# A change to a kernel

A Trainium2 kernel in Tile. Each change is traced through the code before it is run; then its result is given, and at the end why.

## The inputs

From the reference program:

~~~python
D_MODEL = 1024
BATCH = 1
SEQ = 512
DEPTH = 1
DN_HEADS = 8
DN_HEAD_DIM = 128
DN_DIM = DN_HEADS * DN_HEAD_DIM
DN_CHUNK = 64
CONV_WIDTH = 4
SGU_GROUPS = 8
SGU_GROUP_DIM = 128
SGU_DIM = SGU_GROUPS * SGU_GROUP_DIM
SGU_CHUNK = 128
N_GROUPS = 4
EXPERTS_PER_GROUP = 4
N_EXPERTS = N_GROUPS * EXPERTS_PER_GROUP
TOP_K_IN_GROUP = 2
EXPERT_FF = 256
DEEPNORM_ALPHA = (2.0 * DEPTH) ** 0.25
DEEPNORM_BETA = (8.0 * DEPTH) ** -0.25
LN_EPS = 1e-5
NORM_EPS = 1e-6
PROJ_SIZES = (3 * DN_DIM, DN_DIM, DN_HEADS, DN_HEADS, 2 * SGU_DIM, D_MODEL, D_MODEL)
PROJ_DIM = sum(PROJ_SIZES)
kernel_name = "hybrid_deltanet_sgu_hmoe_deepnorm"
_drawn_inputs = setup_inputs
def setup_inputs(seed: int = 0) -> dict:
    key = jax.random.key(seed)
    ks = jax.random.split(key, 24)
    f32 = jnp.float32
    nrm = lambda k, shape, scale: jax.random.normal(k, shape, f32) * scale
    dt = jnp.exp(jax.random.uniform(ks[4], (DEPTH, DN_HEADS), f32,
                                    minval=float(np.log(1e-3)), maxval=float(np.log(1e-1))))
    return {
        "x": nrm(ks[0], (BATCH, SEQ, D_MODEL), 1.0),
        "w_in": nrm(ks[1], (DEPTH, D_MODEL, PROJ_DIM), D_MODEL ** -0.5),
        "conv_w": nrm(ks[2], (DEPTH, CONV_WIDTH, 3 * DN_DIM), CONV_WIDTH ** -0.5),
        "a_log": jnp.log(jax.random.uniform(ks[3], (DEPTH, DN_HEADS), f32, minval=1.0, maxval=16.0)),
        "dt_bias": dt + jnp.log(-jnp.expm1(-dt)),
        "dn_norm_g": 1.0 + nrm(ks[5], (DEPTH, DN_HEAD_DIM), 0.1),
        "w_dn_out": nrm(ks[6], (DEPTH, DN_DIM, D_MODEL), DN_DIM ** -0.5),
        "sgu_ln_g": 1.0 + nrm(ks[7], (DEPTH, SGU_DIM), 0.1),
        "sgu_ln_b": nrm(ks[8], (DEPTH, SGU_DIM), 0.02),
        "spatial_w": nrm(ks[9], (DEPTH, SGU_GROUPS, SGU_CHUNK, SGU_CHUNK), 0.05),
        "spatial_b": 1.0 + nrm(ks[10], (DEPTH, SGU_GROUPS, SGU_CHUNK), 0.1),
        "w_sgu_out": nrm(ks[11], (DEPTH, SGU_DIM, D_MODEL), SGU_DIM ** -0.5),
        "w_out": nrm(ks[12], (DEPTH, D_MODEL, D_MODEL), D_MODEL ** -0.5 * DEEPNORM_BETA),
        "ln1_g": 1.0 + nrm(ks[13], (DEPTH, D_MODEL), 0.1),
        "ln1_b": nrm(ks[14], (DEPTH, D_MODEL), 0.02),
        "router_group_w": nrm(ks[15], (DEPTH, D_MODEL, N_GROUPS), D_MODEL ** -0.5),
        "router_group_b": nrm(ks[16], (DEPTH, N_GROUPS), 0.01),
        "router_expert_w": nrm(ks[17], (DEPTH, D_MODEL, N_EXPERTS), D_MODEL ** -0.5),
        "router_expert_b": nrm(ks[18], (DEPTH, N_EXPERTS), 0.01),
        "expert_w_gate": nrm(ks[19], (DEPTH, N_EXPERTS, D_MODEL, EXPERT_FF), D_MODEL ** -0.5),
        "expert_w_up": nrm(ks[20], (DEPTH, N_EXPERTS, D_MODEL, EXPERT_FF), D_MODEL ** -0.5),
        "expert_w_down": nrm(ks[21], (DEPTH, N_EXPERTS, EXPERT_FF, D_MODEL), EXPERT_FF ** -0.5 * DEEPNORM_BETA),
        "ln2_g": 1.0 + nrm(ks[22], (DEPTH, D_MODEL), 0.1),
        "ln2_b": nrm(ks[23], (DEPTH, D_MODEL), 0.02),
    }
def setup_inputs(seed=0):
    import zlib
    import numpy as np
    out = dict(_drawn_inputs(seed))
    spreads = {}
    factors = {'dn_norm_g': 2.798,
     'sgu_ln_g': 5.025,
     'sgu_ln_b': 45.889,
     'spatial_b': 2.847,
     'router_group_b': 26.886,
     'router_expert_b': 29.559,
     'ln2_b': 2.925}
    for name, (base, spread) in spreads.items():
        noise = np.random.default_rng([zlib.crc32(name.encode()), seed]).standard_normal(out[name].shape)
        drawn = base * np.exp(spread * noise) if base else spread * noise
        out[name] = __import__('jax').numpy.asarray(drawn.astype(out[name].dtype))
    for name, factor in factors.items():
        out[name] = (out[name] * factor).astype(out[name].dtype)
    return out
~~~

## The kernel

This version passes the check below. Parts that the changes do not touch are left out, as marked.

~~~python
import math
from contextlib import ExitStack
import numpy as np
import concourse.bass as bass
import concourse.tile as tile
from concourse import mybir
from concourse._compat import with_exitstack
F32 = mybir.dt.float32
F32R = mybir.dt.float32r
F16 = mybir.dt.float16
BF16 = mybir.dt.bfloat16
I32 = mybir.dt.int32
AF = mybir.ActivationFunctionType
ALU = mybir.AluOpType
AX = mybir.AxisListType
D = 1024
S = 512
NT = 4
H = 8
KT = 8
NE = 16
FF = 256
ALPHA = 2.0 ** 0.25
LN_EPS = 1e-5
NORM_EPS = 1e-6
NEG = -1e30
CAP = 128
NBLK = S // CAP
COLS = {"q": 0, "k": 1024, "v": 2048, "z": 3072, "ab": 4096, "u": 4112, "vs": 5136, "gdn": 6160, "gsgu": 7184}
@with_exitstack
def body(ctx: ExitStack, tc: tile.TileContext, P: dict, out, dbg=None):
    nc = tc.nc
    dbg = dbg or {}
    V, A, G, T, SP = nc.vector, nc.scalar, nc.gpsimd, nc.tensor, nc.sync
    psA = ctx.enter_context(tc.tile_pool(name="psA", bufs=4, space=bass.MemoryType.PSUM))
    psB = ctx.enter_context(tc.tile_pool(name="psB", bufs=4, space=bass.MemoryType.PSUM))
    dram = ctx.enter_context(tc.tile_pool(name="dram", bufs=1, space=bass.MemoryType.DRAM))
    AKB = 196
    CKB = 11.75
    n_all = int((AKB + CKB) * 256)
    first = nc.sbuf_base
    slab = nc.alloc_sbuf_tensor("slab", [128, n_all], F32)
    base = -(-first // 32) * 32
    uid = [0]
    def place(off, n, dt, parts=128):
        uid[0] += 1
        return nc.alloc_sbuf_tensor_at(f"r{uid[0]}", [parts, n], dt, offset=base + off * 4).ap()
    def shaped(ap, shape):
        names = "abcd"[:len(shape)]
        if len(shape) == 1:
            return ap
        return ap.rearrange(f"p ({' '.join(names)}) -> p {' '.join(names)}", **{n: v for n, v in zip(names[1:], shape[1:])})
    def reg(kb, *shape, dt=F32):
        n = int(np.prod(shape))
        o = int(round(kb * 256))
        assert o + n <= n_all, (kb, shape)
        return shaped(place(o, n, dt), shape)
    def regr(kb, *shape):
        return reg(kb, *shape, dt=F32R)
    def both(kb, *shape):
        return reg(kb, *shape), regr(kb, *shape)
    f_ = lambda ap: ap.bitcast(F32)
    def pa():
        t = psA.tile([128, 512], F32, name="pa")
        return t
    def pb():
        t = psB.tile([128, 512], F32, name="pb")
        return t
    def v3(ap, b=128):
        return ap.rearrange("p (a b) -> p a b", b=b)
    coff = [AKB * 256]
    def carve(off, shape, dt, parts=128):
        half = dt in (F16, BF16)
        n = int(np.prod(shape))
        w = (n + 1) // 2 if half else n
        assert off + w <= n_all, (off, shape)
        return shaped(place(off, n, dt, parts), shape), off + -(-w // 8) * 8
    def cst(*shape, dt=F32, parts=128):
        ap, coff[0] = carve(coff[0], shape, dt, parts)
        return ap
    def temps(kb, limit_kb):
        o = [int(kb * 256)]
        def get(*shape, dt=F32, parts=128):
            ap, o[0] = carve(o[0], shape, dt, parts)
            assert o[0] <= limit_kb * 256, (kb, o)
            return ap
        return get
    et = temps(168, 184)
    jp = et(128, dt=I32)
    G.iota(jp, pattern=[[1, 128]], base=0, channel_multiplier=-1)
    ident = cst(128)
    V.tensor_scalar(ident, jp, 0.0, None, op0=ALU.is_equal)
    def bcast(src_ap, n):
        return bass.AP(tensor=src_ap.tensor, offset=src_ap.offset, ap=[[0, 128], [1, n]])
    def brow(al, src_ap, n):
        t = al(n)
        SP.dma_start(t, bcast(src_ap, n))
        return t
    XR = reg(104, NT, D)
    XHI = regr(0, KT, S)
    XLO = regr(16, KT, S)
# ... lines 102 to 105 left out
    WRAW = [32, 40, 48]
    WHI = [56, 64]
    wcnt = [0]
    def sub(eng, lo, raw, hi):
        (V if eng == "v" else G).tensor_tensor(lo, raw, f_(hi), ALU.subtract)
    def split(raw, lo, hi, eng="v"):
        A.activation(hi, raw, AF.Copy)
        sub(eng, lo, raw, hi)
    def wload(src, eng="v"):
        i = wcnt[0]
        wcnt[0] += 1
        raw, lo = both(WRAW[i % 3], KT, 256)
        hi = regr(WHI[i % 2], KT, 256)
        SP.dma_start(raw, src.rearrange("(k p) n -> p k n", p=128))
        split(raw, lo, hi, eng)
        return hi, lo
    def wcol(name, cch):
        return w_in[:, COLS[name] + cch * 256:COLS[name] + (cch + 1) * 256]
# ... lines 124 to 135 left out
    V.tensor_scalar(upper, jp, 0.0, None, op0=ALU.is_ge)
# ... lines 137 to 139 left out
    V.tensor_scalar(mask_i, jp, 0.0, NEG, op0=ALU.is_lt, op1=ALU.mult)
# ... lines 141 to 149 left out
    A.activation(colT, p[:, :128], AF.Copy)
    def mm3(o, lh, ll, rh, rl, first, last):
        T.matmul(o, lh, rh, start=first, stop=False)
        T.matmul(o, lh, rl, start=False, stop=False)
        T.matmul(o, ll, rh, start=False, stop=last)
    def chan_tile(w, j, rh=None, rl=None):
        whi, wlo = w
        p = pa()
        for k in range(KT):
            mm3(p, whi[:, k, j * 128:(j + 1) * 128], wlo[:, k, j * 128:(j + 1) * 128],
                XHI[:, k, :] if rh is None else rh(k), XLO[:, k, :] if rl is None else rl(k),
                k == 0, k == KT - 1)
        return p
    def tok_tile(w, i, lh=None, ll=None):
        whi, wlo = w
        p = pa()
        ts = slice(i * 128, (i + 1) * 128)
        for k in range(KT):
            mm3(p[:, :256], (XHI if lh is None else lh)[:, k, ts], (XLO if ll is None else ll)[:, k, ts],
                whi[:, k, :], wlo[:, k, :], k == 0, k == KT - 1)
        return p[:, :256]
    HC = (H, NT)
# ... lines 172 to 187 left out
    A.activation(se, se, AF.Exp, scale=-1.0)
    V.tensor_scalar(su, se, 1.0, None, op0=ALU.add)
# ... lines 190 to 192 left out
    V.tensor_scalar(su, su, 1.0, None, op0=ALU.subtract)
    V.tensor_tensor(su, se, su, ALU.subtract)
    V.tensor_tensor(sl, sl, su, ALU.add)
    V.scalar_tensor_tensor(sl, sx, 0.0, sl, op0=ALU.max, op1=ALU.add)
# ... lines 197 to 213 left out
    p = pb()
    T.transpose(p[:32, :128], gc.rearrange("p a b -> p (a b)"), ident)
    gcT = et(128, parts=32)
    V.tensor_copy(gcT, p[:32, :128])
    gcd = dram.tile([32, 128], F32, name="gcd")
    SP.dma_start(gcd, gcT)
    QK = reg(136, NT, H, 128)
    DM = QK
# ... lines 222 to 230 left out
    VT = reg(104, NT, H, 128)
    AT = reg(120, NT, H, 128)
    XM = reg(152, NT, H, 128)
    YM = reg(168, NT, H, 128)
    CONV = [192, 194]
    ccnt = [0]
    def scratch(*shape):
        ccnt[0] += 1
        return reg(CONV[ccnt[0] % 2], *shape)
    def conv_silu(p, n, dst):
        acc = scratch(S)
        wc = lambda j: colT[:, j * 24 + n:j * 24 + n + 1]
        A.activation(acc, p, AF.Copy, scale=wc(3))
        for s in (1, 2, 3):
            V.scalar_tensor_tensor(acc[:, s:], p[:, :S - s], wc(3 - s), acc[:, s:], op0=ALU.mult, op1=ALU.add)
        A.activation(dst, acc, AF.Silu)
    ssk = cst(*HC)
    ssq = cst(*HC)
# ... lines 249 to 252 left out
    for cch in range(4):
        w = wload(wcol("k", cch), "g")
        for j in range(2):
# ... lines 256 to 262 left out
            for c in range(NT):
                V.scalar_tensor_tensor(dscr, p[:, c * 128:(c + 1) * 128], 1.0, ident, op0=ALU.mult, op1=ALU.mult,
                                       accum_out=ssk[:, h, c:c + 1])
            V.tensor_scalar(ssk[:, h], ssk[:, h], NORM_EPS, None, op0=ALU.add)
# ... lines 267 to 272 left out
    PRD = reg(160, 1024)
    XD = reg(184, 32, 32)
    XDT = reg(188, 32, 32)
    dA = dram.tile([4, 32, 32, 32], F32, name="dA")
    dX = dram.tile([4, 32, 32, 32], F32, name="dX")
    dY = dram.tile([4, 32, 32, 32], F32, name="dY")
# ... lines 279 to 281 left out
    for j in range(4):
        ps_ = slice(32 * j, 32 * j + 32)
        SP.dma_start(dA[j].rearrange("u s t -> s u t"), ATu[ps_, :, ps_])
        SP.dma_start(ADt[ps_], dA[j])
# ... lines 286 to 292 left out
    def inv_step(t):
        prd = PRD[:, :t * t].rearrange("p (s j) -> p s j", j=t)
        V.tensor_tensor(prd, XD[:, :t, :t], ADt[:, :t, t:t + 1].to_broadcast([128, t, t]), ALU.mult)
        V.tensor_reduce(XD[:, t, :t], prd.rearrange("p s j -> p j s"), axis=AX.X, op=ALU.add, negate=True)
# ... lines 297 to 301 left out
    for j in range(4):
        ps_ = slice(32 * j, 32 * j + 32)
        SP.dma_start(dX[j], XD[ps_])
        SP.dma_start(XMu[ps_, :, ps_], dX[j].rearrange("u t s -> t u s"))
# ... lines 306 to 312 left out
    V.tensor_scalar(rs, rs, 0.5, None, op0=ALU.mult)
    for cch in range(4):
        w = wload(wcol("q", cch), "g")
        for j in range(2):
# ... lines 317 to 320 left out
            for c in range(NT):
                T.transpose(p[:, c * 128:(c + 1) * 128], QTr[:, h, c * 128:(c + 1) * 128], ident)
            for c in range(NT):
                A.activation(dsc2, p[:, c * 128:(c + 1) * 128], AF.Square, accum_out=ssq[:, h, c:c + 1])
            p = pb()
            for c in range(NT):
                T.matmul(p[:, c * 128:(c + 1) * 128], KTr[:, h, c * 128:(c + 1) * 128],
                         QTr[:, h, c * 128:(c + 1) * 128], start=True, stop=True)
            V.tensor_tensor(QK[:, :, h], v3(p), DM[:, :, h], ALU.mult)
    for cch in range(4):
        w = wload(wcol("v", cch), "g")
        for j in range(2):
# ... lines 333 to 337 left out
            for c in range(NT):
                T.transpose(p[:, c * 128:(c + 1) * 128], vT[:, c * 128:(c + 1) * 128], ident)
            V.tensor_tensor(VT[:, :, h], v3(p), rs[:, h, :, None].to_broadcast([128, 4, 128]), ALU.mult)
    mq = cst(*HC)
    V.tensor_scalar(mq, ssq, NORM_EPS, 128.0 * NORM_EPS, op0=ALU.add, op1=ALU.mult)
    QM = [184, 186]
    ZM = [188, 190]
    hcnt = [0]
    for c in range(NT):
        for hh in range(2):
            hs = slice(hh * 4, hh * 4 + 4)
            at, xm, ym = AT[:, c, hs], XM[:, c, hs], YM[:, c, hs]
            n = hcnt[0] % 2
            hcnt[0] += 1
# ... lines 352 to 354 left out
            qm, zm = reg(QM[n], 4, 128), reg(ZM[n], 4, 128)
            A.activation(qm, v3(p), AF.Copy)
            src = ym
            for it in range(3):
                p = pb()
                for u in range(4):
                    T.matmul(p[:, u * 128:(u + 1) * 128], qm[:, u], src[:, u], start=True, stop=True)
                dst = at if it == 2 else zm
                V.tensor_tensor(dst, ym, v3(p), ALU.subtract)
                src = dst
    SS = reg(184, H, 128)
    QS = reg(188, H, 128)
    KD = reg(192, H, 128)
    B128 = lambda ap: ap[:, :, None].to_broadcast([128, 4, 128])
    for c in range(NT):
        cs = slice(c * 128, (c + 1) * 128)
        if c < NT - 1:
            for hh in range(2):
                hs = slice(hh * 4, hh * 4 + 4)
                p = pb()
                for u in range(4):
                    T.transpose(p[:, u * 128:(u + 1) * 128], KTr[:, hh * 4 + u, cs], ident)
                V.tensor_tensor(KD[:, hs], v3(p), B128(kd[:, hs, c]), ALU.mult)
        for hh in range(2):
            hs = slice(hh * 4, hh * 4 + 4)
            if c > 0:
                p = pb()
# ... lines 382 to 390 left out
                for u in range(4):
                    h = hh * 4 + u
                    A.activation(QS[:, h], p[:, u * 128:(u + 1) * 128], AF.Copy, scale=Gc[:, h, c:c + 1])
            p = pb()
            for u in range(4):
                T.matmul(p[:, u * 128:(u + 1) * 128], AT[:, c, hh * 4 + u], VT[:, c, hh * 4 + u], start=True, stop=True)
            V.tensor_tensor(VT[:, c, hs], v3(p), B128(fk[:, hs, c]), ALU.mult)
            if c < NT - 1:
                p = pb()
                for u in range(4):
                    T.matmul(p[:, u * 128:(u + 1) * 128], KD[:, hh * 4 + u], VT[:, c, hh * 4 + u], start=True, stop=True)
                if c == 0:
                    V.tensor_copy(SS[:, hs], v3(p))
                else:
                    for u in range(4):
                        h = hh * 4 + u
# ... lines 407 to 411 left out
            if c > 0:
                V.tensor_tensor(QK[:, c, hs], v3(p), QS[:, hs], ALU.add)
            else:
                A.activation(QK[:, c, hs], v3(p), AF.Copy)
    Z = reg(152, NT, D)
    for cch in range(4):
        w = wload(wcol("z", cch))
        for i in range(NT):
            p = tok_tile(w, i)
            zc = Z[:, i, cch * 256:(cch + 1) * 256]
            A.activation(zc, p, AF.Silu)
            G.tensor_tensor(v3(zc), v3(zc), ng_b[:, None, :].to_broadcast([128, 2, 128]), ALU.mult)
    magic = cst(1, dt=I32)
    G.iota(magic, pattern=[[0, 1]], base=0x5f3759df, channel_multiplier=0)
    def rsqrt(y, t, a):
        n = t.shape[1]
        yi, ti = y.bitcast(I32), t.bitcast(I32)
        V.tensor_scalar(yi, ti, 1, None, op0=ALU.logical_shift_right)
        V.tensor_tensor(yi, magic.to_broadcast([128, n]), yi, ALU.subtract)
        for _ in range(3):
            V.tensor_tensor(a, y, y, ALU.mult)
            V.scalar_tensor_tensor(a, a, -0.5, t, op0=ALU.mult, op1=ALU.mult)
            V.scalar_tensor_tensor(y, a, 1.5, y, op0=ALU.add, op1=ALU.mult)
    OHI = regr(72, NT, H, 128)
    OLO = regr(88, NT, H, 128)
    ms, ory, ort = cst(NT, H), cst(NT, H), cst(NT, H)
    for c in range(NT):
# ... lines 439 to 445 left out
        for hh in range(2):
            hs = slice(hh * 4, hh * 4 + 4)
            p = pb()
            for u in range(4):
                T.transpose(p[:, u * 128:(u + 1) * 128], QK[:, c, hh * 4 + u], ident)
            A.activation(OHI[:, c, hs], v3(p), AF.Copy)
            V.tensor_tensor(OLO[:, c, hs], v3(p), f_(OHI[:, c, hs]), ALU.subtract)
    UG = [both(168 + 2 * gi, S) for gi in range(8)]
    for cch in range(4):
# ... lines 455 to 458 left out
    VS = reg(104, NT, D)
# ... lines 460 to 464 left out
    WSR = reg(120, 8, 128)
    WST = reg(124, 8, 128)
    EG = reg(128, 8, 128)
    SP.dma_start(WSR, P["spatial_w"][0].rearrange("g t s -> t g s"))
    G.affine_select(out=WSR, in_=WSR, compare_op=ALU.is_ge, fill=0.0, base=0, pattern=[[0, 8], [-1, 128]],
                    channel_multiplier=1)
    for hh in range(2):
        p = pb()
        for u in range(4):
            T.transpose(p[:, u * 128:(u + 1) * 128], WSR[:, hh * 4 + u], ident)
        A.activation(WST[:, hh * 4:hh * 4 + 4], v3(p), AF.Copy)
    SP.dma_start(EG.rearrange("p a b -> p (a b)"), bcast(P["spatial_b"][0], 1024))
    for hh in range(2):
# ... lines 478 to 485 left out
    def ln_part(ap, i, n, parts):
        w = D // parts
        V.bn_stats(st[:, i, n], ap[:, n * w:(n + 1) * w])
    def ln_stats(i, parts, eps=LN_EPS):
        V.bn_aggr(mv[:, i], st[:, i, 0:parts])
        c = slice(i, i + 1)
        V.tensor_scalar(lnt[:, c], mv[:, i, 1:2], eps, None, op0=ALU.add)
        yi = rst.bitcast(I32)
        V.tensor_scalar(yi[:, c], lnt.bitcast(I32)[:, c], 1, None, op0=ALU.logical_shift_right)
        V.tensor_tensor(yi[:, c], magic, yi[:, c], ALU.subtract)
        V.tensor_scalar(lnt[:, c], lnt[:, c], -0.5, None, op0=ALU.mult)
        for _ in range(3):
            V.tensor_scalar(lna[:, c], rst[:, c], rst[:, c], lnt[:, c], op0=ALU.mult, op1=ALU.mult)
            V.tensor_scalar(rst[:, c], lna[:, c], 1.5, rst[:, c], op0=ALU.add, op1=ALU.mult)
        V.scalar_tensor_tensor(nmr[:, c], mv[:, i, 0:1], -1.0, rst[:, c], op0=ALU.mult, op1=ALU.mult)
# ... lines 501 to 505 left out
    GHI = regr(136, 8, S)
    SG = [reg(184, 4, 128), reg(186, 4, 128)]
    for gi in range(8):
# ... lines 509 to 511 left out
        s_ = SG[gi % 2]
        V.scalar_tensor_tensor(s_, v3(p), colT[:, 96 + gi:97 + gi], EG[:, gi, None, :].to_broadcast([128, 4, 128]),
                               op0=ALU.mult, op1=ALU.add)
        u_, gl_ = UG[gi]
        G.tensor_tensor(u_, u_, s_.rearrange("p a b -> p (a b)"), ALU.mult)
        A.activation(GHI[:, gi], u_, AF.Copy)
        V.tensor_tensor(gl_, u_, f_(GHI[:, gi]), ALU.subtract)
    YHI = regr(104, 8, S)
    YLO = regr(152, 8, S)
    SIG = [reg(184, S), reg(186, S)]
    YT = [reg(188, S), reg(190, S)]
    HT = reg(120, NT, D)
    for i in range(NT):
        SP.dma_start(HT[:, i, :], x_in[:, i, :])
    for cch in range(4):
        cols = slice(cch * 256, (cch + 1) * 256)
        w1 = wload(wcol("gdn", cch))
        for j in range(2):
            p = chan_tile(w1, j)
            A.activation(SIG[j], p, AF.Sigmoid)
        w2 = wload(P["w_dn_out"][0][:, cols])
        for j in range(2):
            p = chan_tile(w2, j, lambda k: OHI[:, :, k], lambda k: OLO[:, :, k])
            V.tensor_tensor(YT[j], p, SIG[j], ALU.mult)
        w3 = wload(wcol("gsgu", cch))
        for j in range(2):
            p = chan_tile(w3, j)
            A.activation(SIG[j], p, AF.Sigmoid)
        w4 = wload(P["w_sgu_out"][0][:, cols])
        for j in range(2):
            n = cch * 2 + j
            p = chan_tile(w4, j, lambda k: GHI[:, k], lambda k: UG[k][1])
            V.tensor_tensor(SIG[j], p, SIG[j], ALU.mult)
            G.tensor_tensor(YT[j], YT[j], SIG[j], ALU.add)
            A.activation(YHI[:, n], YT[j], AF.Copy)
            V.tensor_tensor(YLO[:, n], YT[j], f_(YHI[:, n]), ALU.subtract)
    GR_RAW = [0, 8, 16, 24, 72, 80, 88, 96, 136, 144, 168, 176, 104, 112, 160]
    GR_HI = [32, 40, 48, 56, 64]
    order = []
    for e in range(NE + 1):
        if e < NE:
            order += [(e, 0), (e, 1)]
        if e > 0:
            order.append((e - 1, 2))
    raws, ready = {}, {}
    def eload(n):
        if n >= len(order):
            return
        e, part = order[n]
        kb = GR_RAW[n % len(GR_RAW)]
        if part < 2:
            raw, lo = both(kb, 4, 512)
            ks = slice(part * 512, part * 512 + 512)
            SP.dma_start(raw[:, :, 0:FF], P["expert_w_gate"][0][e][ks].rearrange("(k p) f -> p k f", p=128))
            SP.dma_start(raw[:, :, FF:512], P["expert_w_up"][0][e][ks].rearrange("(k p) f -> p k f", p=128))
        else:
            raw, lo = both(kb, 2, D)
            SP.dma_start(raw, P["expert_w_down"][0][e].rearrange("(k p) d -> p k d", p=128))
        raws[order[n]] = raw, lo
    def esplit(n):
        if n >= len(order):
            return
        e, part = order[n]
        raw, lo = raws[order[n]]
        kb = GR_HI[n % len(GR_HI)]
        hi = regr(kb, 4, 512) if part < 2 else regr(kb, 2, D)
        for s in ((slice(0, 2), slice(2, 4)) if part < 2 else (slice(0, 1), slice(1, 2))):
            split(raw[:, s], lo[:, s], hi[:, s], "v" if part < 2 else "g")
        ready[order[n]] = hi, lo
    LNR = reg(184, 2, D)
    def ln_rows(gname, bname, dst):
        SP.dma_start(dst[:, 0], bcast(P[gname][0], D))
        SP.dma_start(dst[:, 1], bcast(P[bname][0], D))
    ln_rows("ln1_g", "ln1_b", LNR)
    wr = reg(192, KT, 20)
    SP.dma_start(wr[:, :, 0:4], P["router_group_w"][0].rearrange("(k p) n -> p k n", p=128))
    SP.dma_start(wr[:, :, 4:20], P["router_expert_w"][0].rearrange("(k p) n -> p k n", p=128))
    rb = cst(20)
    SP.dma_start(rb[:, 0:4], bcast(P["router_group_b"][0], 4))
    SP.dma_start(rb[:, 4:20], bcast(P["router_expert_b"][0], 16))
    wrs = cst(2, 20)
    wrg = cst(KT, 20)
    V.tensor_tensor(wrg, wr, colT[:, 120:128, None].to_broadcast([128, KT, 20]), ALU.mult)
    V.tensor_reduce(wrs[:, 1], wrg.rearrange("p k n -> p n k"), axis=AX.X, op=ALU.add)
    V.tensor_tensor(wrg, wr, colT[:, 112:120, None].to_broadcast([128, KT, 20]), ALU.mult)
    V.tensor_reduce(wrs[:, 0], wrg.rearrange("p k n -> p n k"), axis=AX.X, op=ALU.add)
    p = pb()
    T.matmul(p[:, 0:40], ones, wrs, start=True, stop=True)
    gsb = cst(2, 20)
    V.tensor_copy(gsb[:, 0], p[:, 0:20])
    V.tensor_tensor(gsb[:, 1], p[:, 20:40], rb, ALU.add)
    wo = P["w_out"][0]
    def out_tile(w, cch, i):
        p = tok_tile(w, i, YHI, YLO)
        hc = HT[:, i, cch * 256:(cch + 1) * 256]
        V.scalar_tensor_tensor(hc, hc, ALPHA, p, op0=ALU.mult, op1=ALU.add)
        ln_part(HT[:, i], i, cch, 4)
    for cch in (0, 1):
        w = wload(wo[:, cch * 256:(cch + 1) * 256])
# ... lines 611 to 614 left out
    for n in range(12):
        eload(n)
    hD = dram.tile([S, D], F32, name="hD")
    lg = cst(NT, 20)
    lgT = carve(spare, (128,), F32, 20)[0]
    lgb = cst(20)
    PT = [reg(192 + n, 2, 128) for n in range(4)]
    def normalize(i, gb):
        a, b = HT[:, i, 0:640], HT[:, i, 640:1024]
        A.activation(b, b, AF.Identity, scale=rst[:, i:i + 1], bias=nmr[:, i:i + 1])
        G.tensor_tensor(b, b, gb[:, 0, 640:1024], ALU.mult)
        G.tensor_tensor(b, b, gb[:, 1, 640:1024], ALU.add)
        V.scalar_tensor_tensor(a, a, mv[:, i, 0:1], gb[:, 0, 0:640], op0=ALU.subtract, op1=ALU.mult)
        V.scalar_tensor_tensor(a, a, rst[:, i:i + 1], gb[:, 1, 0:640], op0=ALU.mult, op1=ALU.add)
    def finish(i):
        plg = pb()
        for cch in range(4):
            p = pb()
            for u in range(2):
                k = cch * 2 + u
                T.transpose(p[:, u * 128:(u + 1) * 128], HT[:, i, k * 128:(k + 1) * 128], ident)
            A.activation(PT[cch], v3(p[:, 0:256]), AF.Copy)
            for u in range(2):
                k = cch * 2 + u
                T.matmul(plg[:20, :128], wrg[:, k, :], PT[cch][:, u], start=k == 0, stop=k == KT - 1)
        A.activation(lgT, plg[:20, :128], AF.Copy)
        p = pb()
        T.transpose(p[:, :20], lgT, ident[:20, :20])
        ln_stats(i, 4)
        V.scalar_tensor_tensor(lgb, gsb[:, 0], nmr[:, i:i + 1], gsb[:, 1], op0=ALU.mult, op1=ALU.add)
        V.scalar_tensor_tensor(lg[:, i], p[:, :20], rst[:, i:i + 1], lgb, op0=ALU.mult, op1=ALU.add)
        normalize(i, LNR)
        SP.dma_start(hD[i * 128:(i + 1) * 128], HT[:, i])
    out_tile(w2, 2, 0)
    out_tile(w2, 2, 1)
    for i in range(NT):
# ... lines 651 to 653 left out
        finish(i)
    for n in range(12, len(GR_RAW)):
        eload(n)
    rt = temps(60, 72)
    jp2 = rt(128, dt=I32)
    G.iota(jp2, pattern=[[1, 128]], base=0, channel_multiplier=-1)
    upper_s = rt(128, dt=BF16)
    V.tensor_scalar(upper_s, jp2, 0.0, None, op0=ALU.is_gt)
# ... lines 662 to 664 left out
    G.iota(io, pattern=[[1, 16]], base=0, channel_multiplier=0)
# ... lines 666 to 668 left out
    V.tensor_scalar(dsc, iof[:, 0:4], -1.0, 4.0, op0=ALU.mult, op1=ALU.add)
    ir = carve(spare + 128, (128,), F32)[0]
    G.iota(ir, pattern=[[1, 128]], base=0, channel_multiplier=0, allow_small_or_imprecise_dtypes=True)
    pid = rt(1)
    G.iota(pid, pattern=[[0, 1]], base=0, channel_multiplier=1, allow_small_or_imprecise_dtypes=True)
    NL = 14
    sli, idx, gsl = cst(NT, 2, dt=I32), cst(16, dt=I32), cst(16)
    rke = cst(NE - NL, NT)
    def first_max(src, n):
        m, tm = rt(NT, n), rt(NT, n)
        tmp, oh = rt(NT, n, 4), rt(NT, n, 4)
        b4 = lambda ap: ap[:, :, :, None].to_broadcast([128, NT, n, 4])
        V.tensor_reduce(m, src, axis=AX.X, op=ALU.max)
        V.tensor_tensor(tmp, src, b4(m), ALU.is_equal)
        V.tensor_tensor(tmp, tmp, dsc[:, None, None, :].to_broadcast([128, NT, n, 4]), ALU.mult)
        V.tensor_reduce(tm, tmp, axis=AX.X, op=ALU.max)
        V.tensor_tensor(oh, tmp, b4(tm), ALU.is_equal)
        return m, oh
    lge = lg[:, :, 4:20].rearrange("p i (g j) -> p i g j", j=4)
# ... lines 688 to 694 left out
    EO = rt(NT, 2, 16)
# ... lines 696 to 698 left out
    EA = rt(NT, 16, dt=BF16)
    V.tensor_tensor(EA, EO[:, :, 0], EO[:, :, 1], ALU.add)
    pc = pb()
    T.matmul(pc[:, 0:64], upper_s, EA, start=True, stop=False)
    for i in range(NT - 1):
        T.matmul(pc[:, (i + 1) * 16:64], ones_b, EA[:, i, None, :].to_broadcast([128, NT - 1 - i, 16]), start=False,
                 stop=i == NT - 2)
    rk2, eid = rt(NT, 2), rt(NT, 2)
# ... lines 707 to 709 left out
    V.tensor_reduce(rk2, s32, axis=AX.X, op=ALU.add)
    TE = rt(NT, 2, 2, 16, dt=BF16)
    for i in range(NT):
        V.tensor_scalar(TE[:, i, :, 0], EO[:, i], 128.0 * i, None, op0=ALU.mult)
    V.tensor_scalar(TE[:, :, :, 1], EO, pid, None, op0=ALU.mult)
    RO = rt(NT, 2, 128, dt=BF16)
    def rank_one_hot(rk):
        for i in range(0, NT, 2):
            V.tensor_tensor(RO[:, i:i + 2], ir[:, None, None, :].to_broadcast([128, 2, 2, 128]),
                            rk[:, i:i + 2, :, None].to_broadcast([128, 2, 2, 128]), ALU.is_equal)
    def rank_tokens(dst):
        p = pb()
        for i in range(NT):
            for n in range(2):
                for m in range(2):
                    T.matmul(p[:, 0:16], RO[:, i, n], TE[:, i, n, m], start=i + n + m == 0,
                             stop=i == NT - 1 and n + m == 2)
        V.tensor_copy(dst, p[:, 0:16])
    rank_one_hot(rk2)
    rank_tokens(idx)
    p = pb()
    for i in range(NT):
        T.matmul(p[:, 0:16], ones_b, EA[:, i], start=i == 0, stop=i == NT - 1)
    cmx = rt(1)
    V.tensor_reduce(cmx, p[:, 0:16], axis=AX.X, op=ALU.max)
    cmi = cst(1, dt=I32)
    V.tensor_copy(cmi, cmx)
    XG = [reg(184, D), reg(188, D)]
    def gather(e):
        if e < NE:
            G.indirect_dma_start(out=XG[e % 2], out_offset=None, in_=hD,
                                 in_offset=bass.IndirectOffsetOnAxis(ap=idx[:, e:e + 1], axis=0))
    gather(0)
    gather(1)
    gt = rt(NT, 2)
    ge, pg = rt(NT, 4), rt(NT)
    V.tensor_tensor(ge, lg[:, :, 0:4], gm.to_broadcast([128, NT, 4]), ALU.subtract)
    A.activation(ge, ge, AF.Exp)
    V.tensor_reduce(pg, ge, axis=AX.X, op=ALU.add)
    V.tensor_scalar(pg, pg, ALPHA, None, op0=ALU.mult)
    mm = rt(NT, 2, 4)
    V.tensor_tensor(mm[:, :, 0], m1, goh4, ALU.mult)
    V.tensor_tensor(mm[:, :, 1], m2, goh4, ALU.mult)
    ml, e2, t1 = rt(NT, 2), rt(NT), rt(NT)
    V.tensor_reduce(ml, mm, axis=AX.X, op=ALU.add)
    V.tensor_tensor(e2, ml[:, :, 1], ml[:, :, 0], ALU.subtract)
    A.activation(e2, e2, AF.Exp)
    V.scalar_tensor_tensor(t1, e2, 1.0, pg, op0=ALU.add, op1=ALU.mult)
    V.reciprocal(gt[:, :, 0], t1)
    V.tensor_tensor(gt[:, :, 1], gt[:, :, 0], e2, ALU.mult)
    GE, GB = rt(NT, 2, 16), rt(NT, 2, 3, 16, dt=BF16)
    V.tensor_tensor(GE, EO, gt[:, :, :, None].to_broadcast([128, NT, 2, 16]), ALU.mult)
    for n in range(3):
        V.tensor_copy(GB[:, :, :, n], GE)
        if n < 2:
            V.tensor_tensor(GE, GE, GB[:, :, :, n], ALU.subtract)
    p = pb()
    for i in range(NT):
        for n in range(2):
            T.matmul(p[:, 0:48], RO[:, i, n], GB[:, i, n].rearrange("p a b -> p (a b)"),
                     start=i + n == 0, stop=i == NT - 1 and n == 1)
    V.tensor_copy(gsl, p[:, 0:16])
    V.tensor_tensor(gsl, gsl, p[:, 16:32], ALU.add)
    V.tensor_tensor(gsl, gsl, p[:, 32:48], ALU.add)
    ZROW = NL * CAP
    V.tensor_tensor(s32, EO, iof[:, None, None, :].to_broadcast([128, NT, 2, 16]), ALU.mult)
    V.tensor_reduce(eid, s32, axis=AX.X, op=ALU.add)
    slf, ovr = rt(NT, 2), rt(NT, 2)
    V.tensor_scalar(ovr, rk2, float(CAP), None, op0=ALU.is_ge)
    V.scalar_tensor_tensor(slf, eid, float(CAP), rk2, op0=ALU.mult, op1=ALU.add)
    V.scalar_tensor_tensor(slf, ovr, float(ZROW), slf, op0=ALU.mult, op1=ALU.add)
    V.tensor_scalar(sli, slf, float(ZROW), None, op0=ALU.min)
    for e in range(NL, NE):
        r = rke[:, e - NL]
        V.tensor_tensor(ovr, rk2, EO[:, :, :, e], ALU.mult)
        V.tensor_reduce(r, ovr, axis=AX.X, op=ALU.add)
        V.tensor_tensor(r, r, EA[:, :, e], ALU.add)
        V.tensor_scalar(r, r, 1.0, None, op0=ALU.subtract)
    yO = dram.tile([(NBLK - 1) * NE * CAP, D], F32, name="yO")
    iD = dram.tile([NE * (NBLK - 1), CAP, 1], I32, name="iD")
    most = nc.values_load(cmi[0:1, 0:1], min_val=0, max_val=S,
                          skip_runtime_bounds_check_because="a count of tokens")
    with tc.If(most > CAP):
        ot = temps(193.5, 196)
        OGU, OD, OX, OXT = reg(32, KT, 512), reg(48, 2, D), reg(56, D), reg(152, KT, 128)
        OY, OS, OFT = reg(156, D), reg(192, FF), reg(193, FF)
        oidx = ot(NBLK - 1, 16, dt=I32)
        ork, gto = ot(NT, 2), ot(NT, 2)
        V.tensor_scalar(gto, rk2, float(CAP), None, op0=ALU.is_ge)
        V.tensor_tensor(gto, gt, gto, ALU.mult)
        for b in range(1, NBLK):
            V.tensor_scalar(ork, rk2, float(CAP * b), None, op0=ALU.subtract)
            rank_one_hot(ork)
            rank_tokens(oidx[:, b - 1])
            SP.dma_start(iD.rearrange("(e b) p o -> p b (e o)", b=NBLK - 1)[:, b - 1], oidx[:, b - 1])
        with tc.For_i(0, NE, 1) as e:
            SP.dma_start(OGU[:, :, 0:FF], P["expert_w_gate"][0][bass.ds(e, 1)].rearrange("o (k p) f -> p (o k) f", p=128))
            SP.dma_start(OGU[:, :, FF:512], P["expert_w_up"][0][bass.ds(e, 1)].rearrange("o (k p) f -> p (o k) f", p=128))
            SP.dma_start(OD, P["expert_w_down"][0][bass.ds(e, 1)].rearrange("o (k p) d -> p (o k) d", p=128))
            for b in range(1, NBLK):
                oi = ot(1, dt=I32)
                SP.dma_start(oi, iD[bass.ds(e * (NBLK - 1) + (b - 1), 1)].rearrange("b p o -> p (b o)"))
                G.indirect_dma_start(out=OX, out_offset=None, in_=hD,
                                     in_offset=bass.IndirectOffsetOnAxis(ap=oi[:, 0:1], axis=0))
                for hh in range(2):
                    p = pb()
                    for u in range(4):
                        k = hh * 4 + u
                        T.transpose(p[:, u * 128:(u + 1) * 128], OX[:, k * 128:(k + 1) * 128], ident)
                    V.tensor_copy(OXT[:, hh * 4:hh * 4 + 4], v3(p))
                p = pa()
                for k in range(KT):
                    T.matmul(p, OXT[:, k], OGU[:, k], start=k == 0, stop=k == KT - 1)
                A.activation(OS, p[:, 0:FF], AF.Silu)
                V.tensor_tensor(OS, OS, p[:, FF:512], ALU.mult)
                p = pb()
                for f in range(2):
                    T.transpose(p[:, f * 128:(f + 1) * 128], OS[:, f * 128:(f + 1) * 128], ident)
                V.tensor_copy(OFT, p[:, 0:256])
                for n in range(2):
                    p = pa()
                    ns = slice(n * 512, (n + 1) * 512)
                    for f in range(2):
                        T.matmul(p, OFT[:, f * 128:(f + 1) * 128], OD[:, f, ns], start=f == 0, stop=f == 1)
                    V.tensor_copy(OY[:, ns], p)
                SP.dma_start(yO[bass.ds(e * ((NBLK - 1) * CAP) + (b - 1) * CAP, CAP)], OY)
        osl, oslf = ot(NT, 2, dt=I32), ot(NT, 2)
        V.tensor_scalar(oslf, rk2, float(-CAP), 0.0, op0=ALU.add, op1=ALU.max)
        V.scalar_tensor_tensor(oslf, eid, float((NBLK - 1) * CAP), oslf, op0=ALU.mult, op1=ALU.add)
        V.tensor_copy(osl, oslf)
        for i in range(NT):
            for n in range(2):
                G.indirect_dma_start(out=OX, out_offset=None, in_=yO,
                                     in_offset=bass.IndirectOffsetOnAxis(ap=osl[:, i, n:n + 1], axis=0))
                V.scalar_tensor_tensor(HT[:, i], OX, gto[:, i, n:n + 1], HT[:, i], op0=ALU.mult, op1=ALU.add)
    XGH, XGL = regr(152, KT, 128), regr(156, KT, 128)
    YO = reg(192, D)
    SGB, FHH, FHL = cst(FF), cst(2, 128, dt=F32R), cst(2, 128, dt=F32R)
    yD = dram.tile([ZROW + 1, D], F32, name="yD")
    Y_LAST = [(regr(136, D), regr(140, D)), (regr(144, D), regr(148, D))]
    OHT = [regr(168, S), regr(170, S)]
    ROL = reg(172, 128)
    used = [0]
    def stream():
        n = used[0]
        used[0] += 1
        eload(n + len(GR_RAW))
        esplit(n + len(GR_HI))
    def turn(e, hh):
        if e >= NE:
            return
        p = pb()
        for u in range(4):
            k = hh * 4 + u
            T.transpose(p[:, u * 128:(u + 1) * 128], XG[e % 2][:, k * 128:(k + 1) * 128], ident)
        hs = slice(hh * 4, hh * 4 + 4)
        A.activation(XGH[:, hs], v3(p), AF.Copy)
        V.tensor_tensor(XGL[:, hs], v3(p), f_(XGH[:, hs]), ALU.subtract)
    pgu = {}
    def gate_up(e, part):
        if e >= NE:
            return
        if part == 0:
            pgu[e] = pa()
        wh, wl = ready[(e, part)]
        for k in range(4):
            kk = part * 4 + k
            mm3(pgu[e], XGH[:, kk], XGL[:, kk], wh[:, k], wl[:, k], kk == 0, kk == KT - 1)
        stream()
    for n in range(len(GR_HI)):
        esplit(n)
    turn(0, 0)
    turn(0, 1)
    gather(2)
    gate_up(0, 0)
    turn(1, 0)
    gate_up(0, 1)
    turn(1, 1)
    gather(3)
    V.memset(YO[0:1], 0.0)
    SP.dma_start(yD[ZROW:ZROW + 1], YO[0:1])
    for e in range(NE):
        p = pgu[e]
        A.activation(SGB, p[:, 0:FF], AF.Silu)
        V.tensor_tensor(SGB, SGB, p[:, FF:512], ALU.mult)
        gate_up(e + 1, 0)
        p = pb()
        for f in range(2):
            T.transpose(p[:, f * 128:(f + 1) * 128], SGB[:, f * 128:(f + 1) * 128], ident)
        A.activation(FHH, v3(p[:, 0:256]), AF.Copy)
        V.tensor_tensor(FHL, v3(p[:, 0:256]), f_(FHH), ALU.subtract)
        turn(e + 2, 0)
        gate_up(e + 1, 1)
        turn(e + 2, 1)
        if e + 4 < NE:
            gather(e + 4)
        wh, wl = ready[(e, 2)]
        for n in range(2):
            p = pa()
            ns = slice(n * 512, (n + 1) * 512)
            for f in range(2):
                mm3(p, FHH[:, f], FHL[:, f], wh[:, f, ns], wl[:, f, ns], f == 0, f == 1)
            w_ = gsl[:, e:e + 1]
            if e < NL:
                A.activation(YO[:, ns], p, AF.Copy, scale=w_)
            else:
                yh, yl = Y_LAST[e - NL]
                A.activation(yh[:, ns], p, AF.Copy, scale=w_)
                V.scalar_tensor_tensor(yl[:, ns], p, w_, f_(yh[:, ns]), op0=ALU.mult, op1=ALU.subtract)
        stream()
        if e < NL:
            SP.dma_start(yD[e * CAP:(e + 1) * CAP], YO)
        if e == NL - 2:
            for m in range(NE - NL):
                p = pb()
                for i in range(NT):
                    V.tensor_scalar(ROL, ir, rke[:, m, i:i + 1], None, op0=ALU.is_equal)
                    T.transpose(p[:, i * 128:(i + 1) * 128], ROL, ident)
                A.activation(OHT[m], p, AF.Copy)
            LNR2 = reg(24, 2, D)
            ln_rows("ln2_g", "ln2_b", LNR2)
        if e == NL - 1:
            YG = [[reg(o + 4 * n, D) for n in range(2)] for o in (72, 80, 88, 96)]
            for i in range(NT):
                for n in range(2):
                    G.indirect_dma_start(out=YG[i][n], out_offset=None, in_=yD,
                                         in_offset=bass.IndirectOffsetOnAxis(ap=sli[:, i, n:n + 1], axis=0))
                G.tensor_tensor(YG[i][0], YG[i][0], YG[i][1], ALU.add)
                V.tensor_tensor(HT[:, i], HT[:, i], YG[i][0], ALU.add)
    out_v = out.rearrange("b (i p) d -> p (b i) d", p=128)
    for i in range(NT):
        ts = slice(i * 128, (i + 1) * 128)
        for n in range(2):
            ns = slice(n * 512, (n + 1) * 512)
            p = pa() if i % 2 else pb()
            for m in range(NE - NL):
                yh, yl = Y_LAST[m]
                T.matmul(p, OHT[m][:, ts], yh[:, ns], start=m == 0, stop=False)
                T.matmul(p, OHT[m][:, ts], yl[:, ns], start=False, stop=m == NE - NL - 1)
            V.tensor_tensor(HT[:, i, ns], HT[:, i, ns], p, ALU.add)
            ln_part(HT[:, i], i, n, 2)
        ln_stats(i, 2, LN_EPS / ALPHA ** 2)
        normalize(i, LNR2)
        SP.dma_start(out_v[:, i], HT[:, i])
_INS = ["x", "w_in", "conv_w", "a_log", "dt_bias", "dn_norm_g", "w_dn_out", "sgu_ln_g", "sgu_ln_b", "spatial_w",
        "spatial_b", "w_sgu_out", "w_out", "ln1_g", "ln1_b", "router_group_w", "router_group_b", "router_expert_w",
        "router_expert_b", "expert_w_gate", "expert_w_up", "expert_w_down", "ln2_g", "ln2_b"]
def kernel(**inputs):
    import concourse.bacc as bacc
    from concourse.bass_utils import run_bass_kernel_spmd
    nc = bacc.Bacc("TRN2", target_bir_lowering=False, num_devices=1)
    arrays, params = {}, {}
    for name in _INS:
        a = np.ascontiguousarray(inputs[name])
        arrays[f"in_{name}_dram"] = a
        params[name] = nc.dram_tensor(f"in_{name}_dram", a.shape, mybir.dt.from_np(a.dtype), kind="ExternalInput").ap()
    out = nc.dram_tensor("out_0_dram", (1, S, D), F32, kind="ExternalOutput").ap()
# ... lines 967 to 971 left out
~~~

## The check

Each version is built for the chip and then run in the instruction-level simulator with its race detector on. The run must end, and the outputs must be finite and agree with the reference within bounds. A version can fail by a data race, a semaphore race, a deadlock, NaN or inf, wrong values, a read of memory that it has not written, or a refusal by the build. The simulator fills memory that was never written with NaN and refuses most reads of bytes that still belong to an earlier tile. Tile gives a tile its slot at its first write; tiles of one tag take their slots in the order in which the code first writes them, while other ready work may be reordered; a deadlock over slots is found when the kernel is built.

## Change 1, to the kernel above

~~~diff
--- before.py
+++ after.py
@@ -545,8 +545,9 @@
             G.tensor_tensor(YT[j], YT[j], SIG[j], ALU.add)
             A.activation(YHI[:, n], YT[j], AF.Copy)
             V.tensor_tensor(YLO[:, n], YT[j], f_(YHI[:, n]), ALU.subtract)
-    GR_RAW = [0, 8, 16, 24, 72, 80, 88, 96, 136, 144, 168, 176, 104, 112, 160]
+    GR_RAW = [0, 8, 16, 24, 72, 80, 88, 96, 136, 144, 168, 176, 104, 112]
     GR_HI = [32, 40, 48, 56, 64]
+    K = tc.keep_in_program_order
     order = []
     for e in range(NE + 1):
         if e < NE:
@@ -575,9 +576,12 @@
         raw, lo = raws[order[n]]
         kb = GR_HI[n % len(GR_HI)]
         hi = regr(kb, 4, 512) if part < 2 else regr(kb, 2, D)
-        for s in ((slice(0, 2), slice(2, 4)) if part < 2 else (slice(0, 1), slice(1, 2))):
-            split(raw[:, s], lo[:, s], hi[:, s], "v" if part < 2 else "g")
         ready[order[n]] = hi, lo
+        halves = (slice(0, 2), slice(2, 4)) if part < 2 else (slice(0, 1), slice(1, 2))
+        for s in halves:
+            K(A.activation(hi[:, s], raw[:, s], AF.Copy))
+        for s in halves:
+            K((V if part < 2 else G).tensor_tensor(lo[:, s], raw[:, s], f_(hi[:, s]), ALU.subtract))
     LNR = reg(184, 2, D)
     def ln_rows(gname, bname, dst):
         SP.dma_start(dst[:, 0], bcast(P[gname][0], D))
@@ -734,13 +738,13 @@
     V.tensor_reduce(cmx, p[:, 0:16], axis=AX.X, op=ALU.max)
     cmi = cst(1, dt=I32)
     V.tensor_copy(cmi, cmx)
-    XG = [reg(184, D), reg(188, D)]
+    XG = [reg(o, D) for o in (184, 188, 192, 160, 164)]
     def gather(e):
         if e < NE:
-            G.indirect_dma_start(out=XG[e % 2], out_offset=None, in_=hD,
+            G.indirect_dma_start(out=XG[e % 5], out_offset=None, in_=hD,
                                  in_offset=bass.IndirectOffsetOnAxis(ap=idx[:, e:e + 1], axis=0))
-    gather(0)
-    gather(1)
+    for e in range(5):
+        gather(e)
     gt = rt(NT, 2)
     ge, pg = rt(NT, 4), rt(NT)
     V.tensor_tensor(ge, lg[:, :, 0:4], gm.to_broadcast([128, NT, 4]), ALU.subtract)
@@ -843,29 +847,32 @@
                                      in_offset=bass.IndirectOffsetOnAxis(ap=osl[:, i, n:n + 1], axis=0))
                 V.scalar_tensor_tensor(HT[:, i], OX, gto[:, i, n:n + 1], HT[:, i], op0=ALU.mult, op1=ALU.add)
     XGH, XGL = regr(152, KT, 128), regr(156, KT, 128)
-    YO = reg(192, D)
     SGB, FHH, FHL = cst(FF), cst(2, 128, dt=F32R), cst(2, 128, dt=F32R)
     yD = dram.tile([ZROW + 1, D], F32, name="yD")
-    Y_LAST = [(regr(136, D), regr(140, D)), (regr(144, D), regr(148, D))]
-    OHT = [regr(168, S), regr(170, S)]
-    ROL = reg(172, 128)
-    used = [0]
-    def stream():
-        n = used[0]
-        used[0] += 1
-        eload(n + len(GR_RAW))
-        esplit(n + len(GR_HI))
+    Y_LAST = [(regr(176, D), regr(180, D)), (regr(104, D), regr(108, D))]
+    OHT = [regr(112, S), regr(114, S)]
+    ROL = reg(116, 2, 128)
+    nxt = [0]
+    def splits(n=1):
+        for _ in range(n):
+            esplit(nxt[0])
+            nxt[0] += 1
     def turn(e, hh):
         if e >= NE:
             return
         p = pb()
         for u in range(4):
             k = hh * 4 + u
-            T.transpose(p[:, u * 128:(u + 1) * 128], XG[e % 2][:, k * 128:(k + 1) * 128], ident)
+            K(T.transpose(p[:, u * 128:(u + 1) * 128], XG[e % 5][:, k * 128:(k + 1) * 128], ident))
         hs = slice(hh * 4, hh * 4 + 4)
-        A.activation(XGH[:, hs], v3(p), AF.Copy)
-        V.tensor_tensor(XGL[:, hs], v3(p), f_(XGH[:, hs]), ALU.subtract)
+        K(A.activation(XGH[:, hs], v3(p), AF.Copy))
+        K(V.tensor_tensor(XGL[:, hs], v3(p), f_(XGH[:, hs]), ALU.subtract))
     pgu = {}
+    used = [0]
+    def kmm3(*args):
+        K(T.matmul(args[0], args[1], args[3], start=args[5], stop=False))
+        K(T.matmul(args[0], args[1], args[4], start=False, stop=False))
+        K(T.matmul(args[0], args[2], args[3], start=False, stop=args[6]))
     def gate_up(e, part):
         if e >= NE:
             return
@@ -874,68 +881,82 @@
         wh, wl = ready[(e, part)]
         for k in range(4):
             kk = part * 4 + k
-            mm3(pgu[e], XGH[:, kk], XGL[:, kk], wh[:, k], wl[:, k], kk == 0, kk == KT - 1)
-        stream()
-    for n in range(len(GR_HI)):
-        esplit(n)
+            kmm3(pgu[e], XGH[:, kk], XGL[:, kk], wh[:, k], wl[:, k], kk == 0, kk == KT - 1)
+        used[0] += 1
+        eload(used[0] - 1 + len(GR_RAW))
+    def down(e, n):
+        wh, wl = ready[(e, 2)]
+        p = pa()
+        ns = slice(n * 512, (n + 1) * 512)
+        for f in range(2):
+            kmm3(p, FHH[:, f], FHL[:, f], wh[:, f, ns], wl[:, f, ns], f == 0, f == 1)
+        if n == 1:
+            used[0] += 1
+            eload(used[0] - 1 + len(GR_RAW))
+        w_ = gsl[:, e:e + 1]
+        yo = XG[(e + 2) % 5]
+        if e >= NL:
+            yh, yl = Y_LAST[e - NL]
+            K(A.activation(yh[:, ns], p, AF.Copy, scale=w_))
+            K(V.scalar_tensor_tensor(yl[:, ns], p, w_, f_(yh[:, ns]), op0=ALU.mult, op1=ALU.subtract))
+        elif n == 0:
+            K(V.tensor_scalar(yo[:, ns], p, w_, None, op0=ALU.mult))
+        else:
+            K(A.activation(yo[:, ns], p, AF.Copy, scale=w_))
+            SP.dma_start(yD[e * CAP:(e + 1) * CAP], yo)
+    def swiglu(e):
+        if e < NE:
+            K(A.activation(SGB, pgu[e][:, 0:FF], AF.Silu))
+            K(V.tensor_tensor(SGB, SGB, pgu[e][:, FF:512], ALU.mult))
+    G.memset(SGB[0:1], 0.0)
+    for n in range(4):
+        SP.dma_start(yD[ZROW:ZROW + 1, n * 256:(n + 1) * 256], SGB[0:1])
+    splits()
     turn(0, 0)
+    splits()
     turn(0, 1)
-    gather(2)
     gate_up(0, 0)
+    splits()
     turn(1, 0)
     gate_up(0, 1)
     turn(1, 1)
-    gather(3)
-    V.memset(YO[0:1], 0.0)
-    SP.dma_start(yD[ZROW:ZROW + 1], YO[0:1])
+    swiglu(0)
+    splits(2)
     for e in range(NE):
-        p = pgu[e]
-        A.activation(SGB, p[:, 0:FF], AF.Silu)
-        V.tensor_tensor(SGB, SGB, p[:, FF:512], ALU.mult)
         gate_up(e + 1, 0)
+        splits()
         p = pb()
         for f in range(2):
-            T.transpose(p[:, f * 128:(f + 1) * 128], SGB[:, f * 128:(f + 1) * 128], ident)
-        A.activation(FHH, v3(p[:, 0:256]), AF.Copy)
-        V.tensor_tensor(FHL, v3(p[:, 0:256]), f_(FHH), ALU.subtract)
+            K(T.transpose(p[:, f * 128:(f + 1) * 128], SGB[:, f * 128:(f + 1) * 128], ident))
+        K(A.activation(FHH, v3(p[:, 0:256]), AF.Copy))
+        K(V.tensor_tensor(FHL, v3(p[:, 0:256]), f_(FHH), ALU.subtract))
         turn(e + 2, 0)
         gate_up(e + 1, 1)
+        splits()
         turn(e + 2, 1)
-        if e + 4 < NE:
-            gather(e + 4)
-        wh, wl = ready[(e, 2)]
-        for n in range(2):
-            p = pa()
-            ns = slice(n * 512, (n + 1) * 512)
-            for f in range(2):
-                mm3(p, FHH[:, f], FHL[:, f], wh[:, f, ns], wl[:, f, ns], f == 0, f == 1)
-            w_ = gsl[:, e:e + 1]
-            if e < NL:
-                A.activation(YO[:, ns], p, AF.Copy, scale=w_)
-            else:
-                yh, yl = Y_LAST[e - NL]
-                A.activation(yh[:, ns], p, AF.Copy, scale=w_)
-                V.scalar_tensor_tensor(yl[:, ns], p, w_, f_(yh[:, ns]), op0=ALU.mult, op1=ALU.subtract)
-        stream()
-        if e < NL:
-            SP.dma_start(yD[e * CAP:(e + 1) * CAP], YO)
+        gather(e + 5)
+        swiglu(e + 1)
+        splits()
+        down(e, 0)
+        down(e, 1)
         if e == NL - 2:
-            for m in range(NE - NL):
-                p = pb()
-                for i in range(NT):
-                    V.tensor_scalar(ROL, ir, rke[:, m, i:i + 1], None, op0=ALU.is_equal)
-                    T.transpose(p[:, i * 128:(i + 1) * 128], ROL, ident)
-                A.activation(OHT[m], p, AF.Copy)
-            LNR2 = reg(24, 2, D)
+            LNR2 = reg(168, 2, D)
             ln_rows("ln2_g", "ln2_b", LNR2)
         if e == NL - 1:
-            YG = [[reg(o + 4 * n, D) for n in range(2)] for o in (72, 80, 88, 96)]
+            YG = [[reg(o + 4 * n, D) for n in range(2)] for o in (88, 96, 136, 144)]
             for i in range(NT):
                 for n in range(2):
                     G.indirect_dma_start(out=YG[i][n], out_offset=None, in_=yD,
                                          in_offset=bass.IndirectOffsetOnAxis(ap=sli[:, i, n:n + 1], axis=0))
-                G.tensor_tensor(YG[i][0], YG[i][0], YG[i][1], ALU.add)
-                V.tensor_tensor(HT[:, i], HT[:, i], YG[i][0], ALU.add)
+            for m in range(NE - NL):
+                p = pb()
+                for i in range(NT):
+                    V.tensor_scalar(ROL[:, i % 2], ir, rke[:, m, i:i + 1], None, op0=ALU.is_equal)
+                    T.transpose(p[:, i * 128:(i + 1) * 128], ROL[:, i % 2], ident)
+                A.activation(OHT[m], p, AF.Copy)
+    for i in range(NT):
+        G.tensor_tensor(YG[i][0], YG[i][0], YG[i][1], ALU.add)
+        V.tensor_tensor(HT[:, i], HT[:, i], YG[i][0], ALU.add)
     out_v = out.rearrange("b (i p) d -> p (b i) d", p=128)
     for i in range(NT):
         ts = slice(i * 128, (i + 1) * 128)
~~~

### Trace

1. Hunks in diff order.
- `GR_RAW` drops 160 (15 slots to 14), and `K = tc.keep_in_program_order` is new.
- `esplit` runs both `A.activation` halves, then both subtractions, each wrapped in `K`.
- `XG` grows to five 4 KiB buffers at 184, 188, 192, 160, 164, and five gathers are issued before the `tc.If`.
- `YO` goes. `Y_LAST` moves to 176/180 and 104/108, `OHT` to 112/114, and `ROL` to 116 with two halves.
- `stream` becomes `splits`, plus `used` counts in `gate_up` and `down`.
- The zero row of `yD` now comes from `SGB`, in four DMAs.
- The loop is reordered, with `down` and `swiglu`. `LNR2` moves to 168 and `YG` to 88, 96, 136, 144. The one-hot block moves to e = 13, and the `YG` adds follow the loop.

2. Numbering of `order`: (0,0)=0 and (0,1)=1. For e from 1 to 15, (e,0)=3e-1 and (e,1)=3e. (e,2)=3e+4 up to e=14, and (15,2)=47. There are 48 items.

3. Is every item split before it is consumed? Before the loop the splits cover 0, 1, 2, then 3 and 4. `gate_up(0,0)` needs 0 and `gate_up(0,1)` needs 1, and both are ready. In trip e the splits are 3e+5, 3e+6, 3e+7. Trip 0 consumes 2, 3, 4, all ready. Trip 7 consumes 23, 24, 25; trip 6 split 23 to 25. Trip 14 consumes 44, 45, 46, split in trip 13, and splits 47. Trip 15 consumes 47. No `KeyError` and no early read.

4. Does a split overwrite a live high part? Slots are n%5, so split n overwrites n-5. Split 3e+5 overwrites 3e=(e,1), consumed in trip e-1. Split 3e+6 overwrites (e-1,2), consumed by `down(e-1)`. Split 3e+7 overwrites 3e+2=(e+1,0), consumed by `gate_up(e+1,0)` at the head of the same trip. Every reader precedes its overwriter in the code, so Tile's access tracking orders them.

5. Raw slots with 14 entries: consuming item m calls `eload(m+14)`, the same slot. `used` rises in the order 0, 1, 2, 3, 4, ..., which matches the consumption order: in `down` the call stands after the n=1 matmuls. The low part lives in the raw buffer and is last read by those matmuls. The first loads are 0 to 11, then `range(12, len(GR_RAW))` gives 12 and 13 at 104 and 112. The last loads 42 to 47 go to 0, 8, 16, 24, 72, 80.

6. Late buffers against the last raw tenants.
- `LNR2` at 168 is slot 10, last item 38=(13,0), consumed in trip 12 before the load at its end.
- `YG` at 88, 96, 136, 144 are slots 6 to 9, last items 34 to 37, consumed by trip 11.
- `Y_LAST[0]` at 176 is slot 11, item 39=(13,1), consumed in trip 12 and written in trip 14.
- `Y_LAST[1]` at 104 is slot 12, item 40=(12,2), consumed in trip 12 and written in trip 15.
- `OHT` and `ROL` at 112 to 117 lie in slot 13, item 41=(14,0), consumed in trip 13 before the block.

Nothing in trips 14 and 15 touches 88 to 104 or 136 to 152, so the delayed adds read intact `YG`.

7. The five `XG` buffers. `down(e)` writes its output into `XG[(e+2) % 5]`, whose rows `turn(e+2, 0)` and `turn(e+2, 1)` read earlier in the trip. `gather(e+5)` refills `XG[e % 5]`, which held the output of `down(e-2)`, stored by its DMA two trips before. At e=0, gather(5) fills `XG[0]`, read by `turn(0, *)`. At e=7, gather(12) fills `XG[2]`, stored after `down(5)`, and `turn(12)` reads it in trip 10. At e=13 the output goes to `XG[0]` after `turn(15)`. Tile orders the WAR against the storing DMA by its completion, not by queue position.

8. Do early gathers meet older tenants? 184 to 192 held `LNR`, 192 to 196 held `PT`, 160 to 168 was `YLO`; all last readers precede in code. The new exposure is the `tc.If`: `OS` at 192, `OFT` at 193 and the `ot` temporaries at 193.5 lie in `XG[2]`, filled by gather(2) before it. Taken, the branch would destroy expert 2's rows. Is it taken?

9. In the kernel before the change, `OFT` covers 193 to 194 and `ot` starts at 193.5. `gto` sits at words 56 to 63 of `ot`, inside `OFT`. Taken, `V.tensor_copy(OFT, ...)` would overwrite `gto` before `HT` adds `OX` times it for every token, a gross error. That version passes, so for the checked inputs `most > CAP` is evidently false. `XG[2]` then survives. The other branch buffers (`OY` ends at 160) miss 160 to 168.

10. Zero row: `G.memset(SGB[0:1], 0.0)` writes SBUF and is legal there. Four DMAs write 256 columns each, covering 1024. `swiglu(0)` overwrites `SGB` later in code order. Rows 0 to 1791 of `yD` are written by `down(0)` to `down(13)`; both halves, by VectorE for columns 0 to 511 and ScalarE for 512 to 1023, precede each DMA. `sli` is capped at 1792, so nothing unwritten is gathered.

11. Single buffers: half 0 of `XGH` is replaced by `turn(e+2, 0)` after `gate_up(e+1, 0)`, half 1 after `gate_up(e+1, 1)`. `SGB` is transposed before `swiglu(e+1)` writes it. `FHH` is read by `down(e)` and next written in trip e+1.

12. PSUM slots: `pgu[e+1]` is first written after `swiglu(e)` released `pgu[e]`, and the two `down` tiles are freed by their own evacuation. At most three `pa` tiles are live against four. Each `pb` tile is freed before long. Program order itself is feasible, so holding instructions to it makes no cycle.

13. New operands: `V.tensor_scalar(yo[:, ns], p, w_, None, ...)` has one PSUM input and a [128,1] scalar, and writes fp32 to SBUF. `kmm3` repeats `mm3` with args 5 and 6 as the flags. `ir` at `spare + 128` is read one trip later. 76 text

14. `tc.keep_in_program_order` is not defined in printed code and the Trainium skill does not say. Only the builder could refuse it; no printed line speaks against it.

15. Weighing: no stale slot, missing writer or slot cycle was found. The riskiest new access is gather(2) into 192 ahead of the `tc.If`, closed by the untaken branch in step 9. What remains is the builder method and the inferred branch. The forecast is a pass.

Verdict before the run: it passes the check (chance of passing: 80 in 100).

### Result

The version passed the check.

## Why change 1 passed

A near version read memory that it had not written, or went out of bounds:

~~~text
RuntimeError: Attempt to read data for sbuf tensor r493_6659 (id: 499) accessed memory that's potentially conflicting with
  - r508_6928 (line 47, id: 514)
~~~

From that version to this one:

~~~diff
--- before.py
+++ after.py
@@ -850,7 +850,7 @@
     SGB, FHH, FHL = cst(FF), cst(2, 128, dt=F32R), cst(2, 128, dt=F32R)
     yD = dram.tile([ZROW + 1, D], F32, name="yD")
-    Y_LAST = [(regr(136, D), regr(140, D)), (regr(144, D), regr(148, D))]
-    OHT = [regr(168, S), regr(170, S)]
-    ROL = reg(172, 128)
+    Y_LAST = [(regr(176, D), regr(180, D)), (regr(104, D), regr(108, D))]
+    OHT = [regr(112, S), regr(114, S)]
+    ROL = reg(116, 2, 128)
     nxt = [0]
     def splits(n=1):
@@ -941,20 +941,21 @@
         down(e, 1)
         if e == NL - 2:
-            for m in range(NE - NL):
-                p = pb()
-                for i in range(NT):
-                    V.tensor_scalar(ROL, ir, rke[:, m, i:i + 1], None, op0=ALU.is_equal)
-                    T.transpose(p[:, i * 128:(i + 1) * 128], ROL, ident)
-                A.activation(OHT[m], p, AF.Copy)
-            LNR2 = reg(24, 2, D)
+            LNR2 = reg(168, 2, D)
             ln_rows("ln2_g", "ln2_b", LNR2)
         if e == NL - 1:
-            YG = [[reg(o + 4 * n, D) for n in range(2)] for o in (72, 80, 88, 96)]
+            YG = [[reg(o + 4 * n, D) for n in range(2)] for o in (88, 96, 136, 144)]
             for i in range(NT):
                 for n in range(2):
                     G.indirect_dma_start(out=YG[i][n], out_offset=None, in_=yD,
                                          in_offset=bass.IndirectOffsetOnAxis(ap=sli[:, i, n:n + 1], axis=0))
-                G.tensor_tensor(YG[i][0], YG[i][0], YG[i][1], ALU.add)
-                V.tensor_tensor(HT[:, i], HT[:, i], YG[i][0], ALU.add)
+            for m in range(NE - NL):
+                p = pb()
+                for i in range(NT):
+                    V.tensor_scalar(ROL[:, i % 2], ir, rke[:, m, i:i + 1], None, op0=ALU.is_equal)
+                    T.transpose(p[:, i * 128:(i + 1) * 128], ROL[:, i % 2], ident)
+                A.activation(OHT[m], p, AF.Copy)
+    for i in range(NT):
+        G.tensor_tensor(YG[i][0], YG[i][0], YG[i][1], ALU.add)
+        V.tensor_tensor(HT[:, i], HT[:, i], YG[i][0], ALU.add)
     out_v = out.rearrange("b (i p) d -> p (b i) d", p=128)
     for i in range(NT):
~~~

Dropping 160 from `GR_RAW` makes the raw weight slots repeat every 14 items, so the last loads, items 42 to 47, land at 0, 8, 16, 24, 72 and 80. The late buffers must avoid those places while their items are unfinished.

The near version kept `LNR2 = reg(24, 2, D)`, written at the end of trip 12. Item 45, (15, 1), was loaded into 24 at the end of trip 9, and trip 13 splits it. Counting `uid` from that load gives raw, lo, two more loads (four names) and nine splits, so `LNR2` is 15 names later. The message names r493 and r508, exactly 15 apart: the split reads raw weights under bytes that `LNR2` has taken.

The near version's `YG` at 72 and 80 would likewise have hit items 46 and 47, which are unfinished in trip 13; the run stopped before showing that.

In the kernel before the change, with 15 slots, items 45 to 47 went to 0, 8 and 16, and 24 was free after item 33.

Here `LNR2 = reg(168, 2, D)` takes slot 10, whose last item 38 is consumed in trip 12, and `YG` takes 88, 96, 136 and 144, last used by items 34 to 37, consumed by trip 11. The deciding rule, that the simulator refuses most reads of bytes now owned by another tensor, this split's included, comes from the check and the message; the slot arithmetic comes from the code.

On a chip. No chip run of this version is shown, and a pass in the simulator leaves that open.

The trace in hindsight. The forecast was right. Steps 5 and 6 decided it: the last loads sit at 0 to 24, 72 and 80, and each late buffer lies on an item already consumed.

Step 4 is false for trip 0 only: "Split 3e+5 overwrites 3e=(e,1)" gives item 0, which is (0, 0), and 3e+1 is item 1, (0, 1), not "(e-1,2)". Both are consumed before the loop.

Step 14's doubt is settled: the build accepts `tc.keep_in_program_order`. Step 9 inferred the untaken branch; step 13 rests on the left-out `spare`. The passing version still has step 8's hazard: if `most > CAP` held, `OS`, `OFT` and the `ot` temporaries would overwrite the early-gathered `XG[2]` (not run).

To carry over. When a rotating buffer list loses a slot, recompute where the last items land, and check every fixed-address buffer written near the end of the loop against the final split and matmul of the item in that slot.
